# A change to a kernel

A Trainium2 kernel in raw Bass. Each change is traced through the code before it is run; then its result is given, and at the end why.

## The inputs

From the reference program:

~~~python
D_MODEL = 1024
BATCH = 1
SEQ = 256
DEPTH = 2
N_EVEN = (DEPTH + 1) // 2
N_ODD = DEPTH // 2
D_FF = 2816
NORM_EPS = 1e-6
ATTN_HEADS = 8
HEAD_DIM = 64
ATTN_WIDTH = ATTN_HEADS * HEAD_DIM
ROT_DIM = HEAD_DIM // 4
ROPE_THETA = 500000.0
MOBA_BLOCK = 256
MOBA_TOPK = 3
MOBA_Q_CHUNK = 32
LRU_WIDTH = 512
LRU_HEADS = 8
LRU_HEAD_DIM = LRU_WIDTH // LRU_HEADS
LRU_CONV = 4
LRU_C = 8.0
AB_IN = 3 * ATTN_WIDTH + 2 * LRU_WIDTH
AB_OUT = ATTN_WIDTH + LRU_WIDTH
SC_WIDTH = D_MODEL
SC_CONV = 3
DEPTH_2 = 1
GRID_W = 64
CTX_LEN = 256
MIX_WIDTH = D_MODEL
FOURIER_HEAD_DIM = 64
FOURIER_WIDTH = MIX_WIDTH // 4
FOURIER_HEADS = FOURIER_WIDTH // FOURIER_HEAD_DIM
SSD_WIDTH = MIX_WIDTH - FOURIER_WIDTH
SSD_HEAD_DIM = 64
SSD_HEADS = SSD_WIDTH // SSD_HEAD_DIM
SSD_GROUPS = 4
SSD_STATE = 128
GROUP_STATE = SSD_GROUPS * SSD_STATE
CONV_WIDTH = 3
CHUNK = 128
N_MOD = 9
MACARON_WEIGHT = 0.5
EPS = 1e-6
CONV_DIM = GROUP_STATE + SSD_WIDTH + GROUP_STATE
_drawn_inputs = setup_inputs
def setup_inputs(seed=0):
    out = dict(first_inputs(seed))
    for name, value in second_inputs(seed + 1).items():
        if name != "x":
            out[name + "_2"] = value
    return out
def setup_inputs(seed=0):
    import zlib
    import numpy as np
    out = dict(_drawn_inputs(seed))
    spreads = {}
    factors = {'lru_gate_a_b': 27.893,
     'lru_gate_x_b': 8.0,
     'ctx_2': 35.912,
     'ada_b_2': 3.429,
     'ffn1_norm_pre_2': 2.83,
     'ffn1_norm_post_2': 3.506,
     'conv_b_2': 8.0,
     'd_skip_2': 30.123,
     'ffn2_norm_pre_2': 3.141,
     'ffn2_norm_post_2': 3.976,
     'c_ctx_2': 4.283}
    for name, (base, spread) in spreads.items():
        noise = np.random.default_rng([zlib.crc32(name.encode()), seed]).standard_normal(out[name].shape)
        drawn = base * np.exp(spread * noise) if base else spread * noise
        out[name] = jnp.asarray(drawn.astype(out[name].dtype))
    for name, factor in factors.items():
        out[name] = (out[name] * factor).astype(out[name].dtype)
    return out
~~~

## The kernel

This version passes the check below. Parts that the changes do not touch are left out, as marked.

~~~python
from contextlib import ExitStack
import numpy as np
import concourse.bass as bass
from concourse import mybir
F32 = mybir.dt.float32
F32R = mybir.dt.float32r
ACT = mybir.ActivationFunctionType
ALU = mybir.AluOpType
AX = mybir.AxisListType
P = 128
D = 1024
KT = D // P
TOK = 256
TT = TOK // P
FF = 2816
FS = 256
STEPS = FF // FS
HEADS, HD = 8, 64
HALF_ROT = HD // 8
LRU_W = 512
LT = LRU_W // P
LRU_CONV = 4
LRU_C = 8.0
SC_CONV = 3
SSD_H, SSD_P = 12, 64
SSD_W = SSD_H * SSD_P
SSD_G = 4
GW = SSD_W // SSD_G
HPG = SSD_H // SSD_G
FOURIER = 256
XBC_T = (512 + SSD_W + 512) // P
CM_T, XS_T, BM_T = 0, 4, 10
NDT = 2 * SSD_H
N_MOD = 9
EPS = 1e-6
SLOT = 1024
RING = 8
RAW = 4
TAIL = 8
SLOTS_FFN = 6 * STEPS
ADA_N = N_MOD * D // P
ADA_Q = D // P
ADA_RING = 2
ADA_GROUP = ADA_N // 3
PHASES = [("ffn_0", SLOTS_FFN), ("ab", 28), ("ffn_1", SLOTS_FFN),
          ("ctx_ffn", SLOTS_FFN), ("ffn_2", SLOTS_FFN), ("ctx_mix", 11), ("sc", 32), ("ffn_3", SLOTS_FFN),
          ("ffn_4", SLOTS_FFN), ("ssd", 31), ("ffn_5", SLOTS_FFN)]
BASE, NSLOT = {}, 0
for _name, _n in PHASES:
# ... lines 50 to 106 left out
def build(nc, weights, ada_w, x_in, ctx_in, pre_rows, post_rows, small, mod, out):
    with ExitStack() as stack:
        def sb(name, shape, dt=F32):
            return stack.enter_context(nc.sbuf_tensor(name, shape, dt))
        def sem(name):
            return stack.enter_context(nc.semaphore(name))
# ... lines 113 to 127 left out
        ssq = sb("ssq", [P, 4, 2])
        ms = sb("ms", [P, 4])
        rstd = sb("rstd", [P, 4])
        neg_half = sb("neg_half", [P, 8])
# ... lines 132 to 150 left out
        junk = sb("junk", [P, 2, D // 2])
        dn = stack.enter_context(nc.psum_tensor("dn", [P, TT, D], F32))
        gu = stack.enter_context(nc.psum_tensor("gu", [P, TT, 512], F32))
# ... lines 154 to 188 left out
        cx = part(12828, 2, TOK + SC_CONV - 1)
        conv_y = [part(3612, KT // 2, TOK), part(11804, KT // 2, TOK)]
        xbc_of = [part(at, XBC_T, TOK) for at in (3612, 0)]
        bm_tok = part(1536, TT, 512)
        xs_tok = part(7196, TT, SSD_W)
        x_dt_ctx = [part(8732, TT, SSD_W), part(10268, TT, SSD_W)]
        dt_rows = act_tok[0:NDT, 0, :]
        select = actT_lo[:, 0, 0:SSD_H]
        unit, outside = actT_lo[:, 0, P:TOK], actT_lo[:, 1, :].rearrange("p (d c) -> p d c", d=2)
        log_rows = actT_hi[:, :, :].rearrange("p d l -> p (d l)")
        decays = part(3584, SSD_H, 2 * TOK)
        x_tok, y_acc = part(9728, TT, SSD_W), part(11264, TT, SSD_W)
        dft_l = part(9728, 2 * TT, TOK).rearrange("p (m t) l -> p m t l", m=2)
        dft_d, fourier_bd = part(10752, 2, P), part(11008, 2, P)
        x_far = [part(1024, SSD_W), part(1792, SSD_W)]
        dta_wide = part(12800, TT, 2 * P).rearrange("p t (d r) -> p t d r", d=2)
        half_cols = part(13312, XBC_T, 4)
        y_sum = part(3584, TT, SSD_W)
        f_mid = junk[:, :, :].rearrange("p m (f l) -> p m f l", f=2)
        f_T = silu
        f_out = junk[:, 0, :].rearrange("p (f l) -> p f l", f=2)
        cb_far = silu
        state1 = [v[:, 0:SSD_W] for v in (pre_row, shift_row)]
        exps = dt_tmp[:, 0:2, :].rearrange("p a b -> p (a b)")
        far_rate = dt_tmp[:, 4, 0:NDT]
        log_dt, shifts = dt_tmp[:, 2, :], dt_tmp[:, 3, :]
        logs = pcol[:, :, :].rearrange("p a b -> p (a b)")
        own, ends = (logs[:, q * 2 * NDT:(q + 1) * 2 * NDT].rearrange("p (a h) -> p a h", h=SSD_H)[:, 0:4:3, :] for q in range(2))
        u_tok = xn[:, :, 0:FOURIER]
        z_tok = xn[:, :, FOURIER:D]
        landed = [sem(f"landed_{r}") for r in range(RAW)]
        hi_ready, lo_ready, slot_used = sem("hi_ready"), sem("lo_ready"), sem("slot_used")
        consts, late_consts, c_loaded, ctx_loaded, stored = sem("consts"), sem("late_consts"), sem("c_loaded"), sem("ctx_loaded"), sem("stored")
        x_loaded = [sem(f"x_loaded_{t}") for t in range(TT)]
        row_pre, row_post, pre_mod, post_mod = sem("row_pre"), sem("row_post"), sem("pre_mod"), sem("post_mod")
        halves, ssd_consts, dn_scaled, x_scaled = sem("halves"), sem("ssd_consts"), sem("dn_scaled"), sem("x_scaled")
        bias_loaded, warm_ready = sem("bias_loaded"), sem("warm_ready")
        x_half, landed_half, hi_half, lo_half = sem("x_half"), sem("landed_half"), sem("hi_half"), sem("lo_half")
        ssq_ready, rstd_ready, x_new, xn_ready = sem("ssq_ready"), sem("rstd_ready"), sem("x_new"), sem("xn_ready")
# ... lines 228 to 233 left out
        ada_landed = [sem(f"ada_landed_{q}") for q in range(ADA_RING)]
        ada_used, mod_turned, mod_biased, ada_stored = sem("ada_used"), sem("mod_turned"), sem("mod_biased"), sem("ada_stored")
        mixT_psum, mix_hi, mix_lo = sem("mixT_psum"), sem("mix_hi"), sem("mix_lo")
        ab_evac, xc_ready, gates_done, gates_ready = sem("ab_evac"), sem("xc_ready"), sem("gates_done"), sem("gates_ready")
        lam_z, lam_exp, lru_c_ready = sem("lam_z"), sem("lam_exp"), sem("lru_c_ready")
        lru_tanh, lru_decay, lru_ratio, lru_root, rec_ready = sem("lru_tanh"), sem("lru_decay"), sem("lru_ratio"), sem("lru_root"), sem("rec_ready")
        roped, qkT_psum, qkT_hi, qkT_lo = sem("roped"), sem("qkT_psum"), sem("qkT_hi"), sem("qkT_lo")
        scores_done, masked_ready, exp_ready = sem("scores_done"), sem("masked_ready"), sem("exp_ready")
        expT_psum, expT_ready, attn_psum, attn_ready = sem("expT_psum"), sem("expT_ready"), sem("attn_psum"), sem("attn_ready")
        sc_gate, sc_mixed = sem("sc_gate"), sem("sc_mixed")
        dt_wide, dt_turned = sem("dt_wide"), sem("dt_turned")
        dt_z, dt_exp, dta_ready, a_exp = sem("dt_z"), sem("dt_exp"), sem("dta_ready"), sem("a_exp")
        p_psum, p_ready, p_arg, p_exp = sem("p_psum"), sem("p_ready"), sem("p_arg"), sem("p_exp")
        xbc_evac, conv_done, xbc_ready = sem("xbc_evac"), sem("conv_done"), sem("xbc_ready")
        tokT_psum, tok_ready, xdt_ready = sem("tokT_psum"), sem("tok_ready"), sem("xdt_ready")
        state_psum, state_ready, wide_ready = sem("state_psum"), sem("state_ready"), sem("wide_ready")
        state1_ready, far_ready, cb_far_ready = sem("state1_ready"), sem("far_ready"), sem("cb_far_ready")
        skip_ready, x_taken, shift_ready, y_taken = sem("skip_ready"), sem("x_taken"), sem("shift_ready"), sem("y_taken")
        four_psum, four_ready = sem("four_psum"), sem("four_ready")
        yoff_psum, yoff_used, ways_added, tanh_ready = sem("yoff_psum"), sem("yoff_used"), sem("ways_added"), sem("tanh_ready")
        state_tiles = sem("state_tiles")
        cb_psum = sem("cb_psum")
        rows_psum, dec_ready, g_ready, dt_log = sem("rows_psum"), sem("dec_ready"), sem("g_ready"), sem("dt_log")
        row_split_hi, row_split, y_gated = sem("row_split_hi"), sem("row_split"), sem("y_gated")
        y_psum, gsq_ready, gr_ready, y_ready = sem("y_psum"), sem("gsq_ready"), sem("gr_ready"), sem("y_ready")
        late_tiles = {"lru_cols": lru_cols, "rope": rope, "causal": causal, "sc_cols": sc_cols, "ssd_cols": ssd_cols,
                      "tri": tri, "gate_bd": gate_bd}
        ALL_LATE = 16 * (len(late_tiles) + 1)
        def stream_of(s):
            return ctx_x if s in CTX else x
        def dn_bank(b):
            return dn[:, b // 2, (b % 2) * 512:(b % 2) * 512 + 512]
        def any_bank(b):
            return dn_bank(b) if b < 4 else gu[:, b - 4, :] if b < 6 else tp[:, b - 6, :]
        def last_act(s, t):
            c = (slice(None), slice(0, 2), slice(t * P, (t + 1) * P))
            return (actT_hi[c], actT_lo[c]) if s + 1 in EARLY else (hT_hi[c], hT_lo[c])
# ... lines 271 to 342 left out
        def _(pe):
# ... lines 344 to 747 left out
                pe.wait_ge(xdt_ready, 2)
                for d in range(2):
                    for g in range(SSD_G):
                        for t in range(TT):
                            m = pe.matmul(dn[:, d, g * 256:g * 256 + GW], bm_tok[:, t, g * P:(g + 1) * P],
                                          x_dt_ctx[d][:, t, g * GW:(g + 1) * GW], start=t == 0, stop=t == 1)
                    m.then_inc(state_psum, 1)
            def ssd(s, n0):
                xbc = xbc_of[1]
                def x_slot(u, q):
                    col_slot(n0 + 9 + 2 * u + q, xbc_bank(1, u)[:, q * TOK:(q + 1) * TOK])
                def state_slot(u):
                    if u > X_UNITS:
                        pe.wait_ge(conv_done, XBC_BEFORE[1] + u - 3)
                    col_slot(n0 + 9 + X_UNITS + u, xbc_bank(1, u)[:, 0:TOK])
                def fourier_tokens():
                    pe.wait_ge(wide_ready, 4)
                    pe.wait_ge(ssd_consts, 16 * 4)
                    for m_ in range(2):
                        for ft in range(2):
                            for st in range(TT):
                                m = pe.matmul(gu[:, m_, ft * TOK:(ft + 1) * TOK], u_tok[:, st, ft * P:(ft + 1) * P],
                                              dft_l[:, m_, st, :], start=st == 0, stop=st == 1)
                    m.then_inc(four_psum, 1)
                def fourier_channels():
                    pe.wait_ge(four_ready, 1)
                    for ft in range(2):
                        for m_ in range(2):
                            m = pe.matmul(gu[:, 0, ft * TOK:(ft + 1) * TOK], dft_d[:, m_, :], f_mid[:, m_, ft, :],
                                          start=m_ == 0, stop=m_ == 1)
                    m.then_inc(four_psum, 1)
                def fourier_mixed():
                    pe.wait_ge(four_ready, 2)
                    for ft in range(2):
                        m = pe.matmul(gu[:, 1, ft * TOK:(ft + 1) * TOK], fourier_bd[:, ft, :], f_T[:, ft, :],
                                      start=True, stop=True)
                    m.then_inc(four_psum, 1)
                def differences(r):
                    if r == 0:
                        pe.wait_ge(row_split, 1)
                        pe.wait_ge(p_ready, 2)
                    elif r == 1:
                        pe.wait_ge(four_ready, 3)
                    elif r < 4:
                        pe.wait_ge(dec_ready, 2 * (r - 1))
                    else:
                        pe.wait_ge(x_taken, r - 3)
                    for q in range(2):
                        h, bank = 2 * r + q, rows_bank(r)[:, q, :]
# ... lines 797 to 805 left out
                def correlations(g):
# ... lines 807 to 812 left out
                    for st in range(TT):
                        m = pe.matmul(tp[:, 0, st * TOK:(st + 1) * TOK], xbc[:, BM_T + g, st * P:(st + 1) * P],
# ... lines 815 to 917 left out
        def _(act):
            def copy(o, i, done, **kw):
                act.activation(o, i, ACT.Copy, **kw).then_inc(done, 1)
            def first_upper():
                for kk, (there, done) in enumerate(((landed_half, hi_half), (landed[0], hi_ready))):
                    act.wait_ge(there, 16)
                    copy(w_hi[:, 0, half_of(kk)], raw[:, 0, half_of(kk)], done, scale=pre_cols[:, kk:kk + 1])
            def upper(n):
# ... lines 926 to 930 left out
                if n in FIRST_K:
                    for kk, done in enumerate((hi_half, hi_ready)):
                        k, c = FIRST_K[n] + kk, half_of(kk)
                        copy(w_hi[:, n % RING, c], raw[:, n % RAW, c], done, scale=pre_cols[:, k:k + 1])
                    return
                copy(w_hi[:, n % RING, :], raw[:, n % RAW, :], hi_ready)
            def after_slots(n, count):
                for q in range(count):
                    upper(n + q + RING)
            def square(kind, s, t, half, i, scale):
# ... lines 941 to 944 left out
                act.activation(junk[:, half, :], i, ACT.Square, scale=scale,
                               accum_out=ssq[:, c, half:half + 1]).then_inc(ssq_ready, 1)
# ... lines 947 to 964 left out
            def in_half_upper(s, t, half):
                act.wait_ge(hT_psum, 2 * (TT * s + t) + half + 1)
                copy(hT_hi[:, 4 * half:4 * half + 4, t * P:(t + 1) * P],
# ... lines 968 to 1005 left out
            def ffn(s, n0):
                end = LAST[s] - TAIL
                def act_upper(j):
                    act.wait_ge(actT_psum, TURN_N[s, j, None])
                    copy(actT_hi[:, :, :], tp[:, 0, :].rearrange("p (k c) -> p k c", k=2), actT_hi_ready)
                def half_upper(j, t):
                    o = last_act(s, t)[0] if j else actT_hi[:, :, t * P:(t + 1) * P]
                    act.wait_ge(actT_psum, TURN_N[s, j, t])
                    copy(o, half_turned(j, t).rearrange("p (k c) -> p k c", k=2), actT_hi_ready)
                def gate(t, bank):
                    act.activation(silu[:, t, :], gu[:, bank, 0:FS], ACT.Silu,
                                   scale=1.0 if s else rstd[:, t:t + 1]).then_inc(silu_ready, 1)
                def first_opening():
                    act.wait_ge(first_tok, FIRST_N["open", 0, 0])
                    act.wait_ge(rstd_ready, NORM_N["pre", 0, 1])
# ... lines 1021 to 1086 left out
            def ab(s, n0):
                def taken(which, t):
                    copy(qk[:, t, which * HEADS:(which + 1) * HEADS, :], gu[:, which, :].rearrange("p (h d) -> p h d", h=HEADS),
# ... lines 1090 to 1092 left out
                def lru_taken(pair):
                    act.wait_ge(slot_used, n0 + 10 + 2 * pair)
                    copy(lx[:, pair_of(pair), LRU_CONV - 1:], lru_bank(pair), ab_evac)
                def qk_upper(p):
                    act.wait_ge(qkT_psum, p + 1)
                    copy(actT_hi[:, :, :], tp[:, 0, :].rearrange("p (a c) -> p a c", a=2), qkT_hi)
# ... lines 1099 to 1113 left out
                def exp_taken(h):
                    act.wait_ge(expT_psum, h + 1)
                    copy(expT[h], exp_bank(h), expT_ready)
# ... lines 1117 to 1119 left out
                def attn_upper(t):
                    act.wait_ge(mixT_psum, t + 1)
                    copy(hT_hi[:, 0:4, t * P:(t + 1) * P], tp[:, t, :].rearrange("p (k c) -> p k c", k=4), mix_hi)
# ... lines 1123 to 1152 left out
                for t in range(TT):
                    copy(vtok[:, t, :], dn[:, 1, t * 512:(t + 1) * 512], ab_evac)
# ... lines 1155 to 1168 left out
                copy(actT_hi[:, :, :], gelu[:, 0:2, :], mix_hi)
# ... lines 1170 to 1173 left out
                copy(hT_hi[:, 6:8, :], gelu[:, 2:4, :], mix_hi)
# ... lines 1175 to 1179 left out
            def sc(s, n0):
                for i in range(KT):
# ... lines 1182 to 1184 left out
                    copy(cgate[:, i % 2, :], sc_bank(3 * i), sc_gate)
# ... lines 1186 to 1191 left out
                    if i == 4:
                        act.wait_ge(sc_mixed, 4)
                        copy(mixed_to(0)[0], conv_y[0][:, 0:2, :], mix_hi)
                    after_slots(n0 + 3 * i, 3 if i < KT - 1 else 2)
                act.wait_ge(slot_used, n0 + 3 * KT)
                for q in range(1, 4):
                    act.wait_ge(sc_mixed, 4 * q + 4)
                    copy(mixed_to(q)[0], conv_y[q // 2][:, 2 * (q % 2):2 * (q % 2) + 2, :], mix_hi)
                after_slots(n0 + 3 * KT - 1, 1)
                closing(s)
            def dt_turning(turn, n):
                act.wait_ge(slot_used, n + 1)
                copy(dt_rows, tp[0:NDT, 0, 0:TOK], dt_wide)
# ... lines 1205 to 1207 left out
            def centre(turn, u, last):
                act.wait_ge(slot_used, last + 1)
                for q, i in enumerate(XBC_UNITS[turn][u]):
                    o, src = xbc_of[turn][:, i, :], xbc_bank(turn, u)[:, q * TOK:(q + 1) * TOK]
                    if turn and u < TANH_UNITS:
                        m = act.activation(o, src, ACT.Identity, bias=half_cols[:, i, 3:4], scale=half_cols[:, i, 1:2])
                    else:
                        m = act.activation(o, src, ACT.Copy, scale=ssd_cols[:, i, 1:2])
                m.then_inc(xbc_evac, 1)
# ... lines 1217 to 1221 left out
            def ctx_mix(s, n0):
# ... lines 1223 to 1228 left out
                for p in range(5):
# ... lines 1230 to 1236 left out
                    centre(0, p, n + 1)
                    if p == 4:
                        act.wait_ge(p_psum, 1)
                        copy(logs, log_bank(0), p_ready)
# ... lines 1241 to 1246 left out
            def context_x_tokens():
                act.wait_ge(tokT_psum, 1)
                for t in range(TT):
                    copy(xs_tok[:, t, :], x_cols[:, t * SSD_W:(t + 1) * SSD_W], tok_ready)
            def context_b_tokens():
                act.wait_ge(tokT_psum, 2)
                for t, bank in enumerate((x_cols[:, TT * SSD_W:], x_cols[:, 0:512])):
                    copy(bm_tok[:, t, :], bank, tok_ready)
            def context_states():
                for d in range(2):
                    act.wait_ge(state_psum, d + 1)
                    copy(state0[:, d, :, :], dn[:, d, :].rearrange("p (g c) -> p g c", g=SSD_G)[:, :, 0:GW], state_ready)
            def ssd(s, n0):
                def taken(group, t):
                    if group == 0:
                        act.activation(u_tok[:, t, :], gu[:, 0, 0:FOURIER], ACT.Copy)
# ... lines 1263 to 1286 left out
                def x_taken_from(t):
                    act.wait_ge(tokT_psum, 2 + t + 1)
                    copy(x_tok[:, t, :], tok_bank(t), x_taken)
                def cb_taken(g):
# ... lines 1291 to 1293 left out
                    copy(cb_far[:, g % 2, :], tp[:, 0, P:3 * P], cb_far_ready)
# ... lines 1295 to 1298 left out
                        m = act.activation(y_acc[:, t, c], y_sum[:, t, c], ACT.Square, scale=GW ** -0.5,
                                           accum_out=gstat[:, 0, TT * g + t:TT * g + t + 1])
                    m.then_inc(gsq_ready, 1)
                def normed(g):
                    act.wait_ge(gr_ready, g + 1)
                    for t in range(TT):
                        c = slice(g * GW, (g + 1) * GW)
                        m = act.activation(y_sum[:, t, c], y_sum[:, t, c], ACT.Copy, scale=gstat[:, 2, TT * g + t:TT * g + t + 1])
                    m.then_inc(y_ready, 1)
                def y_upper(b):
                    act.wait_ge(mixT_psum, 2 + b + 1)
                    for i in (2 * b, 2 * b + 1):
                        m = act.activation(hT_hi[:, 2 + i, :], y_turned_at(i), ACT.Copy, scale=ssd_norm[:, i:i + 1])
                    m.then_inc(mix_hi, 1)
                dt0, x0, s0 = n0 + 8, n0 + 9, n0 + 15
                opening(s, n0, taken, lambda t: None)
                dt_turning(1, dt0)
                after_slots(dt0, 1)
                dt_exponential(1)
                after_slots(x0, 1)
                act.wait_ge(four_psum, 1)
                copy(f_mid[:, :, :, :], gu[:, :, :].rearrange("p m (f c) -> p m f c", f=2), four_ready)
                act.wait_ge(dt_log, 1)
                act.activation(log_dt, log_dt, ACT.Ln).then_inc(dt_log, 1)
                centre(1, 0, x0 + 1)
                act.wait_ge(four_psum, 2)
                copy(f_T[:, :, :], gu[:, 0, :].rearrange("p (f c) -> p f c", f=2), four_ready)
                after_slots(x0 + 1, 2)
                act.wait_ge(p_psum, 2)
                copy(logs, log_bank(1), p_ready)
                copy(log_rows, tp[:, 1, :], row_split_hi)
                act.wait_ge(four_psum, 3)
                copy(f_out, gu[:, 1, :].rearrange("p (f c) -> p f c", f=2), four_ready)
                tanh(0)
                centre(1, 1, x0 + 3)
                after_slots(x0 + 3, 1)
                act.wait_ge(shift_ready, 1)
                decay(0)
                act.wait_ge(p_arg, 2)
                act.activation(exps[:, 2 * NDT:3 * NDT], exps[:, 2 * NDT:3 * NDT], ACT.Exp).then_inc(p_exp, 1)
                act.activation(exps[:, 3 * NDT:4 * NDT].rearrange("p (d h) -> p d h", d=2), ends, ACT.Exp).then_inc(p_exp, 1)
                act.activation(exps[:, 0:2 * NDT], logs[:, 0:2 * NDT], ACT.Exp).then_inc(p_exp, 1)
                after_slots(x0 + 4, 1)
                decay(1)
                tanh(1)
                centre(1, 2, x0 + 5)
                after_slots(x0 + 5, 1)
# ... lines 1346 to 1348 left out
                centre(1, 3, s0)
                after_slots(s0, 1)
                centre(1, 4, s0 + 1)
                after_slots(s0 + 1, 1)
# ... lines 1353 to 1356 left out
                centre(1, 5, s0 + 2)
                after_slots(s0 + 2, 1)
                decay(4)
                centre(1, 6, s0 + 3)
                after_slots(s0 + 3, 1)
                decay(5)
                cb_taken(0)
                copy(actT_hi[:, :, :], f_out, mix_hi)
                silu_tile(5)
                silu_tile(6)
                centre(1, 7, s0 + 4)
                after_slots(s0 + 4, 1)
                cb_taken(1)
                centre(1, 8, s0 + 5)
                after_slots(s0 + 5, 1)
# ... lines 1372 to 1375 left out
                centre(1, 9, s0 + 6)
                cb_taken(2)
                after_slots(s0 + 6, 1)
# ... lines 1379 to 1381 left out
                centre(1, 10, s0 + 7)
                after_slots(s0 + 7, 1)
# ... lines 1384 to 1395 left out
            act.activation(silu[:, 0, 0:8], neg_half[:], ACT.Silu)
# ... lines 1397 to 1411 left out
        def _(dve):
            steps = [0]
            def then(ins):
                steps[0] += 1
                ins.then_inc(dve_step, 1)
                dve.wait_ge(dve_step, steps[0])
            def rest(n):
# ... lines 1419 to 1421 left out
                if n in FIRST_K:
                    for kk, (there, done) in enumerate(((hi_half, lo_half), (hi_ready, lo_ready))):
                        k, c = FIRST_K[n] + kk, half_of(kk)
                        dve.wait_ge(there, n + 1 if kk else FIRST_KS[n])
                        dve.scalar_tensor_tensor(w_lo[:, r, c], raw[:, n % RAW, c], pre_cols[:, k:k + 1],
                                                 w_hi[:, r, c].bitcast(F32), ALU.mult, ALU.subtract).then_inc(done, 1)
                    return
                dve.wait_ge(hi_ready, n + 1)
                dve.tensor_tensor(w_lo[:, r, :], raw[:, n % RAW, :], w_hi[:, r, :].bitcast(F32),
                                  ALU.subtract).then_inc(lo_ready, 1)
            def after_slots(n, count):
                for q in range(count):
                    rest(n + q + RING)
            def lower(o, i, hi, done):
                dve.tensor_tensor(o, i, hi.bitcast(F32), ALU.subtract).then_inc(done, 1)
# ... lines 1437 to 1445 left out
            def added(s, t, parts=1):
                dve.wait_ge(dn_scaled, 2 * (X_NEW_N[s] - TT + t + 1))
                dve.wait_ge(rstd_ready, NORM_N["post", s, t])
                for q in range(parts):
                    c = slice(q * D // parts, (q + 1) * D // parts)
                    xt = stream_of(s)[:, t, c]
                    dve.scalar_tensor_tensor(xt, xn[:, t, c], rstd[:, 2 + t:3 + t], xt, ALU.mult, ALU.add).then_inc(x_new, 1)
# ... lines 1453 to 1457 left out
            def normalised(s, t):
# ... lines 1459 to 1464 left out
                dve.wait_ge(rstd_ready, NORM_N["pre", s, t])
                dve.scalar_tensor_tensor(xn[:, t, :], i, rstd[:, t:t + 1], row[:], ALU.mult,
                                         ALU.add if s in MOD else ALU.mult).then_inc(xn_ready, 1)
# ... lines 1468 to 1517 left out
            def log1p(tiles):
                u, s1, s2, acc = tiles
                then(dve.tensor_scalar(s1, u, 2.0, None, ALU.add))
                then(dve.reciprocal(s2, s1))
                then(dve.tensor_tensor(s1, u, s2, ALU.mult))
                then(dve.tensor_tensor(s2, s1, s1, ALU.mult))
                then(dve.tensor_scalar(acc, s2, 1.0 / 17, None, ALU.mult))
                for k in range(15, 2, -2):
                    then(dve.scalar_tensor_tensor(acc, acc, 1.0 / k, s2, ALU.add, ALU.mult))
                then(dve.scalar_tensor_tensor(acc, acc, 1.0, s1, ALU.add, ALU.mult))
            def ada_sums(i):
# ... lines 1529 to 1533 left out
                for v in rows:
                    m = dve.tensor_tensor_reduce(ada_out[:, v, :], w, c_row[:, v, :], 1.0, 0.0, ALU.mult, ALU.add, mod_cols[:, i, v:v + 1])
                m.then_inc(ada_used, 1)
            def mod_rows(group):
# ... lines 1538 to 1541 left out
                dve.tensor_tensor(mod_t, tp[0:2 * ADA_GROUP, 1, 0:P], ada_bias[:, group, :], ALU.add).then_inc(mod_biased, 1)
            def decay_rates():
                dve.wait_ge(lam_exp, 1)
                log1p([lru_tmp[:, q, :] for q in (1, 2, 3, 4)])
                then(dve.tensor_scalar(lru_tmp[:, 5, :], lru_tmp[:, 0, :], 0.0, None, ALU.max))
                then(dve.scalar_tensor_tensor(lru_tmp[:, 5, :], lru_tmp[:, 4, :], 2.0, lru_tmp[:, 5, :], ALU.mult, ALU.add))
                dve.tensor_scalar(lru_tmp[:, 6, :], lru_tmp[:, 5, :], LRU_C, None, ALU.mult)
                dve.tensor_scalar(lru_tmp[:, 7, :], lru_tmp[:, 5, :], -LRU_C, None, ALU.mult).then_inc(lru_c_ready, 1)
            def ffn(s, n0):
# ... lines 1551 to 1559 left out
                def gated(j, t, bank):
# ... lines 1561 to 1563 left out
                    else:
                        dve.scalar_tensor_tensor(act_tok[:, t, :], gu[:, bank, FS:512], rstd[:, t:t + 1], silu[:, t, :],
# ... lines 1566 to 1587 left out
                for j in range(2, STEPS - 1):
# ... lines 1589 to 1597 left out
                    if s == 0 and j == 5:
                        dve.wait_ge(late_consts, ALL_LATE)
                        then(dve.tensor_scalar(lru_tmp[:, 0, :], lru_cols[:, :, 7], -1.0, None, ALU.mult))
# ... lines 1601 to 1638 left out
            def ab(s, n0):
                def rotated(t):
# ... lines 1641 to 1648 left out
                    then(m)
                    dve.tensor_tensor(half[0], tmp[0][0], tmp[1][1], ALU.subtract)
                    dve.tensor_tensor(half[1], tmp[1][0], tmp[0][1], ALU.add).then_inc(roped, 1)
                def convolved(pair):
                    dve.wait_ge(ab_evac, 5 + pair)
                    for j in range(LRU_CONV):
                        for i in range(2 * pair, 2 * pair + 2):
                            src, w = lx[:, i, j:j + TOK], lru_cols[:, i, j:j + 1]
                            if j == 0:
                                m = dve.tensor_scalar(xc[:, i, :], src, w, lru_cols[:, i, 4:5], ALU.mult, ALU.add)
                            else:
                                m = dve.scalar_tensor_tensor(xc[:, i, :], src, w, xc[:, i, :], ALU.mult, ALU.add)
                        if j < LRU_CONV - 1:
                            then(m)
# ... lines 1663 to 1667 left out
                def maximum(h):
# ... lines 1669 to 1671 left out
                    for t, c in enumerate((slice(0, P), slice(P, 3 * P))):
                        dve.tensor_tensor_reduce(masked[h % 4][:, c], gu[:, h % 2, c], causal[:, c], 1.0, -3.0e38,
                                                 ALU.add, ALU.max, soft[:, 0, h, t:t + 1]).then_inc(masked_ready, 1)
# ... lines 1675 to 1704 left out
                then(dve.tensor_tensor(igate[:, :, :], igate[:, :, :], xc[:, :, :], ALU.mult))
# ... lines 1706 to 1708 left out
                then(dve.tensor_tensor(rgate[:, :, :], decay[:, :, :], decay[:, :, :], ALU.mult))
                dve.scalar_tensor_tensor(th[:, :, :], rgate[:, :, :], 1.0, th[:, :, :], ALU.add, ALU.mult).then_inc(lru_ratio, 1)
# ... lines 1711 to 1717 left out
                then(dve.tensor_tensor(igate[:, :, :], igate[:, :, :], th[:, :, :], ALU.mult))
                for i in range(LT):
                    m = dve.tensor_tensor_scan(rgate[:, i, :], decay[:, i, :], igate[:, i, :], 0.0, ALU.mult, ALU.add)
                then(m)
                recurrent(0)
                dve.wait_ge(exp_ready, HEADS)
                then(dve.reciprocal(soft[:, 3, :, :], soft[:, 2, :, :]))
# ... lines 1725 to 1739 left out
            def sc(s, n0):
# ... lines 1741 to 1745 left out
                then(dve.tensor_tensor(exp_p[:, :, :], exp_p[:, :, :], dt[:, :, :], ALU.mult))
                then(dve.memset(cx[:, :, 0:SC_CONV - 1], 0.0))
                for i in range(KT):
# ... lines 1749 to 1754 left out
                    for j in range(SC_CONV):
                        src, w = cx[:, i % 2, j:j + TOK], sc_cols[:, i, j:j + 1]
                        if j == 0:
                            then(dve.tensor_scalar(y, src, w, None, ALU.mult))
                        else:
                            then(dve.scalar_tensor_tensor(y, src, w, y, ALU.mult, ALU.add))
# ... lines 1761 to 1776 left out
            def dt_biased(turn):
                z, u, s1, s2, acc, mz, both = dt_parts()
                dve.wait_ge(dt_turned, turn + 1)
                then(dve.tensor_tensor(both(z), both(tp[:, 0, TOK:TOK + TT * NDT]),
                                       ssd_rows[:, 0:NDT].unsqueeze(1).broadcast_to([P, TT, NDT]), ALU.add))
                then(dve.tensor_scalar(u, z, -1.0, None, ALU.mult))
                dve.tensor_tensor(u, z, u, ALU.min).then_inc(dt_z, 1)
                then(dve.tensor_scalar(mz, z, 0.0, None, ALU.max))
            def dt_softplus(turn):
# ... lines 1786 to 1788 left out
                then(dve.scalar_tensor_tensor(both(dt[:, :, :].rearrange("p t h -> p (t h)")), both(acc), 2.0, both(mz), ALU.mult, ALU.add))
# ... lines 1790 to 1795 left out
            def tapped(turn, u):
                cols = half_cols if turn and u < TANH_UNITS else ssd_cols
                dve.wait_ge(xbc_evac, XBC_BEFORE[turn] + u + 1)
                for j, o, v in ((0, slice(1, TOK), slice(0, TOK - 1)), (2, slice(0, TOK - 1), slice(1, TOK))):
                    for q, i in enumerate(XBC_UNITS[turn][u]):
                        y = xbc_of[turn][:, i, o]
                        src = xbc_bank(turn, u)[:, q * TOK + v.start:q * TOK + v.stop]
                        m = dve.scalar_tensor_tensor(y, src, cols[:, i, j:j + 1], y, ALU.mult, ALU.add)
                    if j == 0:
                        then(m)
# ... lines 1806 to 1813 left out
            def ctx_mix(s, n0):
                dve.wait_ge(a_exp, 1)
                then(dve.tensor_scalar(neg_a[:], neg_a[:], -1.0, None, ALU.mult))
# ... lines 1817 to 1826 left out
                            for t in range(TT):
                                dve.wait_ge(hT_hi_ready, 2 * TT * SC + TT * half + t + 1)
                                in_half_lower(SC, t, half)
                    tapped(0, p)
                    after_slots(n0 + 2 + 2 * p, 1)
                dve.wait_ge(p_ready, 1)
                then(dve.tensor_tensor(exp_p[:, :, :], pcol[:, TT:2 * TT, :], pcol[:, 0:TT, :], ALU.subtract))
                for d in range(2):
                    c = slice(d * SSD_H, (d + 1) * SSD_H)
                    m = dve.tensor_tensor(exp_p[:, d, c], exp_p[:, d, c], pcol[:, TT + 1 - d, c], ALU.add)
                m.then_inc(p_arg, 1)
            def ssd(s, n0):
                def selected():
                    a, b = ident[:, 0:SSD_H], ident[:, LOW_ROW:LOW_ROW + SSD_H]
                    dve.tensor_tensor(select, a, b, ALU.add)
                    dve.tensor_scalar(unit, ident[:], 1.0, None, ALU.mult)
                    dve.tensor_scalar(outside, tri[:, :, 0, 0:P], -1.0, 1.0e30, ALU.add, ALU.mult)
                    dve.tensor_scalar(half_cols, ssd_cols[:, :, :], 0.5, None, ALU.mult).then_inc(halves, 1)
                    then(dve.memset(dta_wide, 0.0))
                def rows_lower():
                    c = slice(LOW_ROW, LOW_ROW + SSD_H)
                    dve.wait_ge(row_split_hi, 1)
                    lower(log_rows[c], tp[c, 1, :], log_rows[c], row_split)
                def gated_tiles(u):
                    dve.wait_ge(tanh_ready, u + 1)
                    for q, i in enumerate(XBC_UNITS[1][u]):
                        y = xbc_of[1][:, i, :]
                        m = dve.scalar_tensor_tensor(y, act_tok[:, (q if u < X_UNITS else u) % 2, :], 1.0, y, ALU.add, ALU.mult)
                    m.then_inc(xbc_ready, 1)
                def both_ways(g):
                    heads = slice(g * HPG, (g + 1) * HPG)
                    dve.wait_ge(dec_ready, (g + 1) * HPG)
                    o = decays[:, heads, 0:TOK]
                    dve.tensor_tensor(o, o, decays[:, heads, TOK:2 * TOK], ALU.add).then_inc(ways_added, 1)
                def weighted(g):
                    heads = slice(g * HPG, (g + 1) * HPG)
                    dve.wait_ge(cb_far_ready, g + 1)
                    dve.wait_ge(ways_added, g + 1)
# ... lines 1865 to 1867 left out
                def far_scaled(g):
# ... lines 1869 to 1872 left out
                    for d in range(2):
                        for t in range(TT):
                            for j in range(HPG):
# ... lines 1876 to 1878 left out
                                m = dve.scalar_tensor_tensor(acc, gu[:, t, c:c + SSD_P], exps[:, w:w + 1], acc, ALU.mult, ALU.add)
                            if d:
                                m.then_inc(yoff_used, 1)
                        if d == 0:
                            then(m)
                def y_added(g):
                    c = slice(g * GW, (g + 1) * GW)
                    dve.wait_ge(yoff_used, TT * (g + 1))
                    dve.wait_ge(y_psum, g + 1)
                    dve.tensor_tensor(y_sum[:, :, c], y_bank(), y_acc[:, :, c], ALU.add).then_inc(y_taken, 1)
                    dve.wait_ge(y_taken, g + 1)
                    dve.tensor_tensor(y_sum[:, :, c], y_sum[:, :, c], z_tok[:, :, c], ALU.mult).then_inc(y_gated, 1)
                def y_lower(b):
                    dve.wait_ge(mix_hi, MIX0["ssd"] + 2 + b)
                    for i in (2 * b, 2 * b + 1):
                        m = dve.scalar_tensor_tensor(hT_lo[:, 2 + i, :], y_turned_at(i), ssd_norm[:, i:i + 1],
                                                     hT_hi[:, 2 + i, :].bitcast(F32), ALU.mult, ALU.subtract)
                    m.then_inc(mix_lo, 1)
                dt0, x0, s0 = n0 + 8, n0 + 9, n0 + 15
                opening(s, n0, lambda group, t: None, lambda t: None, lambda q: None)
                dt_biased(1)
                selected()
                after_slots(dt0, 1)
                dt_softplus(1)
                dve.wait_ge(dta_ready, 2)
                dve.tensor_scalar(log_dt, dt[:, :, :].rearrange("p t h -> p (t h)"), 1.0e-37, None, ALU.max).then_inc(dt_log, 1)
                after_slots(x0, 1)
                tapped(1, 0)
                after_slots(x0 + 1, 1)
                rows_lower()
                dve.wait_ge(p_ready, 2)
                dve.wait_ge(dt_log, 2)
                dve.tensor_tensor(shifts, log_dt, logs[:, 0:2 * NDT], ALU.subtract).then_inc(shift_ready, 1)
                dve.tensor_tensor(exps[:, 2 * NDT:3 * NDT].rearrange("p (d h) -> p d h", d=2), ends, own, ALU.subtract).then_inc(p_arg, 1)
                after_slots(x0 + 2, 1)
                gated_tiles(0)
                tapped(1, 1)
                after_slots(x0 + 3, 2)
                gated_tiles(1)
                tapped(1, 2)
                both_ways(0)
                after_slots(x0 + 5, 1)
                gated_tiles(2)
                both_ways(1)
                tapped(1, 3)
                after_slots(s0, 1)
                tapped(1, 4)
                after_slots(s0 + 1, 1)
                gated_tiles(3)
                gated_tiles(4)
                tapped(1, 5)
                after_slots(s0 + 2, 1)
                both_ways(2)
                tapped(1, 6)
                weighted(0)
                after_slots(s0 + 3, 1)
                dve.wait_ge(mix_hi, MIX0["ssd"] + 1)
                lower(actT_lo[:, :, :], f_out, actT_hi[:, :, :], mix_lo)
                tapped(1, 7)
                far_scaled(0)
                after_slots(s0 + 4, 1)
                y_added(0)
                weighted(1)
                tapped(1, 8)
                after_slots(s0 + 5, 1)
                far_scaled(1)
                both_ways(3)
                y_added(1)
                tapped(1, 9)
                weighted(2)
                after_slots(s0 + 6, 1)
                tapped(1, 10)
                far_scaled(2)
                y_added(2)
                weighted(3)
                far_scaled(3)
                y_lower(0)
                y_added(3)
                y_lower(1)
                after_slots(s0 + 7, 1)
                y_lower(2)
                dve.wait_ge(row_pre, PRE_DMA_N[s + 1])
                dve.scalar_tensor_tensor(pre_row[:], mod_row[:], 1.0, pre_row[:], ALU.add, ALU.mult).then_inc(pre_mod, 1)
                closing(s)
            dve.memset(neg_half[:], -0.5).then_inc(halves, 1)
# ... lines 1964 to 1973 left out
                rest(n)
            for s, name in enumerate(SUB):
                {"ctx_mix": ctx_mix, "ab": ab, "sc": sc, "ssd": ssd}.get(name, ffn)(s, BASE[name])
        @block.gpsimd
        def _(pool):
            steps = [0]
            def then(ins):
                steps[0] += 1
                ins.then_inc(pool_step, 1)
                pool.wait_ge(pool_step, steps[0])
            def inverse_root(kind, s, t):
                eps = EPS / 0.25 if kind == "post" and s in FFNS else EPS
                c = slice(t + (2 if kind == "post" else 0), t + (2 if kind == "post" else 0) + 1)
                pool.wait_ge(ssq_ready, 2 * NORM_N[kind, s, t] - 1)
                pool.tensor_scalar(ms[:, c], ssq[:, c, 0], eps, None, ALU.add).then_inc(pool_step, 1)
                pool.wait_ge(ssq_ready, 2 * NORM_N[kind, s, t])
                steps[0] += 1
                pool.wait_ge(pool_step, steps[0])
                then(pool.tensor_tensor(ms[:, c], ms[:, c], ssq[:, c, 1], ALU.add))
                pool.tensor_tensor(rstd[:, c], ms[:, c], neg_half[:, 0:1], ALU.pow).then_inc(rstd_ready, 1)
            def mod_vector(v, q):
                return mod[q * ADA_Q:(q + 1) * ADA_Q, v, :].partition_broadcast(P)
            def by_tile(row):
                return row[:].rearrange("p (i j) -> p i j", i=ADA_Q)
            def rows_load(s):
                pool.dma_start(pre_row[:], pre_rows[s, :].partition_broadcast(P)).then_inc(row_pre, 16)
                if s in MOD:
                    v, shift, scale, _ = MOD[s]
                    pool.dma_start(by_tile(shift_row), mod_vector(v, shift)).then_inc(row_pre, 16)
                    pool.dma_start(by_tile(mod_row), mod_vector(v, scale)).then_inc(row_pre, 16)
            def rows_scaled(s):
                if s in MOD:
                    pool.wait_ge(row_pre, PRE_DMA_N[s])
                    then(pool.tensor_scalar(mod_row[:], mod_row[:], 1.0, None, ALU.add))
                    pool.tensor_tensor(pre_row[:], pre_row[:], mod_row[:], ALU.mult).then_inc(pre_mod, 1)
                    pool.wait_ge(pre_mod, PRE_MOD_N[s])
            def rows_in(s):
                rows_load(s)
                rows_scaled(s)
            def later_states():
                pool.wait_ge(p_exp, 3)
                for d in range(2):
                    w = exps[:, 3 * NDT + d * SSD_H:3 * NDT + (d + 1) * SSD_H].unsqueeze(2).broadcast_to([P, SSD_H, SSD_P])
                    if d == 0:
                        then(pool.tensor_tensor(far_rate.rearrange("p (d h) -> p d h", d=2), exps[:, 2 * NDT:3 * NDT].rearrange("p (d h) -> p d h", d=2),
# ... lines 2019 to 2044 left out
            for s, name in enumerate(SUB):
# ... lines 2046 to 2066 left out
                if name == "ffn_4":
                    pool.wait_ge(slot_used, BASE[name] + 30)
                    for tile_name, tile in (("dft_l", dft_l), ("dft_d", dft_d), ("fourier_bd", fourier_bd)):
# ... lines 2070 to 2074 left out
                if name == "ssd":
                    later_states()
                    far_inputs()
                    for g in range(SSD_G):
# ... lines 2079 to 2083 left out
                        then(pool.tensor_scalar(gstat[:, 1, c], gstat[:, 0, c], EPS, None, ALU.add))
                        pool.tensor_tensor(gstat[:, 2, c], gstat[:, 1, c], neg_half[:, 0:TT], ALU.pow).then_inc(gr_ready, 1)
# ... lines 2086 to 2116 left out
def kernel(x, ffn1_w_gate, ffn1_w_up, ffn1_w_down, ffn2_w_gate, ffn2_w_up, ffn2_w_down, norm_pre,
# ... lines 2118 to 2167 left out
    small_arrays = {
# ... lines 2169 to 2176 left out
        "dft_l": np.stack([by_tile(np.cos(turn_l) / 16), by_tile(np.sin(turn_l) / 16)], axis=1),
        "dft_d": np.stack([np.kron(np.eye(2), np.cos(turn_d) / 8), np.kron(np.eye(2), -np.sin(turn_d) / 8)], axis=1),
# ... lines 2179 to 2191 left out
    mod = nc.dram_tensor("mod", [ADA_N, 2, P], F32, kind="Internal").ap()
# ... lines 2193 to 2198 left out
~~~

## The check

Each version is built for the chip and then run in the instruction-level simulator with its race detector on. The run must end, and the outputs must be finite and agree with the reference within bounds. A version can fail by a data race, a semaphore race, a deadlock, NaN or inf, wrong values, a read of memory that it has not written, or a refusal by the build. The simulator fills memory that was never written with NaN and refuses most reads of bytes that still belong to an earlier tile.

## Change 1, to the kernel above

~~~diff
--- before.py
+++ after.py
@@ -1989,8 +1989,7 @@
                 pool.wait_ge(ssq_ready, 2 * NORM_N[kind, s, t])
                 steps[0] += 1
                 pool.wait_ge(pool_step, steps[0])
-                then(pool.tensor_tensor(ms[:, c], ms[:, c], ssq[:, c, 1], ALU.add))
-                pool.tensor_tensor(rstd[:, c], ms[:, c], neg_half[:, 0:1], ALU.pow).then_inc(rstd_ready, 1)
+                pool.tensor_scalar(rstd[:, c], ssq[:, c, 1], ms[:, c], -0.5, ALU.add, ALU.pow).then_inc(rstd_ready, 1)
             def mod_vector(v, q):
                 return mod[q * ADA_Q:(q + 1) * ADA_Q, v, :].partition_broadcast(P)
             def by_tile(row):
~~~

### Trace

1. The diff has one hunk, inside `inverse_root` on the Pool queue. It removes a `tensor_tensor` add into `ms[:, c]` with its `then` (one `pool_step` increment and wait), and a `tensor_tensor` pow that read `neg_half[:, 0:1]`. It adds one `tensor_scalar` writing `rstd[:, c]` from `ssq[:, c, 1]`, with scalars `ms[:, c]` and -0.5 and ops add, pow. `rstd_ready` keeps its increment of 1. Buffers touched: `ms` [P,4], `ssq` [P,4,2], `rstd` [P,4]. No PSUM is used.

2. Shapes. For pre, t=0, `c` is slice(0,1). For post, t=1, it is slice(3,4). `ms[:, c]` and `rstd[:, c]` are [128,1]. `ssq[:, c, 1]` keeps the slice and drops the last axis, so it is [128,1] at element 2c+1 of the row. The pointer scalar is one fp32 per partition, and all columns lie inside their tensors.

3. Arithmetic. The old result was (ssq0 + eps + ssq1)^-0.5. The new one computes ssq1 + ms, with ms = ssq0 + eps, then raises it to -0.5. The order is in0 op0 scalar1, then op1 scalar2, as in `dve.tensor_scalar(outside, tri[...], -1.0, 1.0e30, ALU.add, ALU.mult)`. Add is commutative, so the base is unchanged. The two operands are sums of squares and eps is positive, so the base is positive and pow gives no NaN. The exponent was -0.5 from `dve.memset(neg_half[:], -0.5)` and is the same immediate now.

4. Does the new read of `ms` see the first write? On the first call steps[0] is 0. The eps add increments `pool_step` to 1, then `steps[0] += 1` gives 1 and `pool.wait_ge(pool_step, 1)` stands before the new instruction. On a second consecutive call the count becomes 2 and the wait is for 2. The same holds for any starting count k: one increment, then a wait for k+1. The Trainium skill's GPSIMD engine reference says a semaphore wait gates on completion with writes landed in SBUF, so the scalar is not stale.

5. Does losing one `then` leave a count off? The removed `then` added 1 to the Python count and 1 to `pool_step` together. Later `then` calls derive targets from `steps[0]`, so both sides fall by 1 per call. A foreign wait on `pool_step` with a fixed number appears in no printed line.

6. Is the second half of `ssq` ready? ACT writes it through `accum_out=ssq[:, c, half:half + 1]` with `ssq_ready`. The wait for 2 * NORM_N remains before the new instruction. For norm number 1 the waits are 1 then 2; for number 5 they are 9 then 10.

7. Who may overwrite `ssq` afterwards? The old reader finished before pow issued, and pow signalled `rstd_ready`. Now the reader itself signals `rstd_ready` on completion. Any ACT write ordered behind that signal is still behind the read. The guards in `square` are among the omitted lines, but this signal promises the same thing as before.

8. Reuse of `ms[:, c]`. The next eps add at the same column follows a read by the last instruction of the earlier call, formerly pow and now `tensor_scalar`. The `ssq_ready` wait of the next call stands before that add, as before the change. Between calls with t=0 and t=1 the columns differ.

9. The readers of `rstd`, such as `gate` with `scale=rstd[:, t:t + 1]` and `normalised`, wait on `rstd_ready`. It rises by exactly 1 per call as before, so thresholds from `NORM_N` hold.

10. `neg_half` is no longer read here, though the `gstat` pow and the ACT Silu still read it. The diff removes no wait on `halves`.

11. Is the operand form legal on Pool? All operands are fp32 SBUF. Pool already runs `tensor_scalar` with add, and pow through `tensor_tensor`. A pointer scalar with an immediate, and pow as the second op of a Pool `tensor_scalar`, are new. The `gstat` path also keeps add EPS and pow in two instructions, which could hint at a builder restriction. The Trainium skill does not say whether Pool's `tensor_scalar` takes pow. This question stays open as a risk of refusal.

12. Weighing: ordering, counts, shapes and values all hold. The riskiest new access is the scalar read of `ms[:, c]`, closed by `pool.wait_ge(pool_step, steps[0])`. The leftover doubt is a build refusal of pow in this form, with no printed line establishing it. The forecast is a pass, with refusal as the main alternative.

Verdict before the run: it passes the check (chance of passing: 62 in 100).

### Result

The version was refused by the build.

~~~text
AssertionError: tensor_scalar on nc.gpsimd: op0=add and op1=pow must each be one of bypass, add, subtract, mult, max, min, is_equal, is_gt, is_ge, is_le, is_lt, the Pool engine's TENSOR_SCALAR op set (neuron-cc: NCC_IXCG966 "Instruction engine check failed (Pool)"; a bit-vector op pair is a Vector-engine-only form there, NCC_IBIR766). not_equal and the bit-vector ops run on nc.vector.tensor_scalar; divide, pow, mod and abs_max on neither engine's tensor_scalar
  line 1977, in build: @block.gpsimd
  line 2043, in _: pre_roots(0)
  line 2038, in pre_roots: inverse_root("pre", s, t)
  line 1992, in inverse_root: pool.tensor_scalar(rstd[:, c], ssq[:, c, 1], ms[:, c], -0.5, ALU.add, ALU.pow).then_inc(rstd_ready, 1)
~~~

## Trying a fix

Step 11 raised this refusal: the `ALU.pow` in the new `tensor_scalar` writing `rstd[:, c]` is the message's `op1=pow`; `op0=add` is admitted. Pow must return to `tensor_tensor`. Fusing the two adds instead still removes one Pool instruction and one `pool_step` increment per norm.

~~~diff
--- before.py
+++ after.py
@@ -1985,10 +1985,7 @@
                 eps = EPS / 0.25 if kind == "post" and s in FFNS else EPS
                 c = slice(t + (2 if kind == "post" else 0), t + (2 if kind == "post" else 0) + 1)
-                pool.wait_ge(ssq_ready, 2 * NORM_N[kind, s, t] - 1)
-                pool.tensor_scalar(ms[:, c], ssq[:, c, 0], eps, None, ALU.add).then_inc(pool_step, 1)
                 pool.wait_ge(ssq_ready, 2 * NORM_N[kind, s, t])
-                steps[0] += 1
-                pool.wait_ge(pool_step, steps[0])
-                pool.tensor_scalar(rstd[:, c], ssq[:, c, 1], ms[:, c], -0.5, ALU.add, ALU.pow).then_inc(rstd_ready, 1)
+                then(pool.tensor_scalar(ms[:, c], ssq[:, c, 0], ssq[:, c, 1], eps, ALU.add, ALU.add))
+                pool.tensor_tensor(rstd[:, c], ms[:, c], neg_half[:, 0:1], ALU.pow).then_inc(rstd_ready, 1)
             def mod_vector(v, q):
                 return mod[q * ADA_Q:(q + 1) * ADA_Q, v, :].partition_broadcast(P)
~~~

Both ops of the new `tensor_scalar` are add, which the message admits, and pow runs in the `tensor_tensor` form that passed before. The later `ssq_ready` wait covers both halves, `then` orders `ms` before pow, and `rstd_ready` still rises by 1 per call. The sum changes only in rounding order. The remaining risk is a refusal of the pointer scalar on Pool, or a semaphore order that rested on the dropped early wait. A pass is likely. Chance of passing: 86 in 100.

The patched version passed the check.

The run confirms that the build admits a Pool `tensor_scalar` with a pointer scalar, an immediate and two adds; it was not run on a chip. The patch cures the fault for the check. It gives up the fused pow and the early eps add between the two `ssq_ready` waits. The message bars pow from `tensor_scalar`. The `gstat` pow needs no mending.

## Why change 1 failed

The message states the deciding rule: both ops of a Pool `tensor_scalar` must belong to the set that it lists, and pow does not. The refusal comes while the instruction is built, so semaphores and timing play no part. Before the change, the pow was a `tensor_tensor` with its exponent in `neg_half`, a form that builds.

On a chip. The build refuses this version, so no program exists and nothing reaches a chip.

The trace in hindsight. Step 11 named the right suspicion, that pow as second op of a Pool `tensor_scalar` is new, then left it open, and step 12 ranked it below a pass. The assumption was that a form with no printed prohibition is more likely legal. The printed code pointed the other way: the Pool pow in `inverse_root` and the one for `gstat` both go through `tensor_tensor` with `neg_half`, a tensor of constants filled by `dve.memset(neg_half[:], -0.5)`. For `gstat`, `tensor_scalar` does the EPS add alone. A tensor of exponents is evidence against the immediate form, although the op list itself comes from the message.

Step 11 also doubted a pointer scalar with an immediate; the patched version uses that pair with two adds and builds. Step 3 used a Vector line, `dve.tensor_scalar(outside, ...)`, for the operand order; it says nothing of which ops Pool accepts.

The patched version keeps the one `rstd_ready` increment of step 9 and passes. Step 4's argument for the scalar read of `ms[:, c]` was not tested: change 1 never ran, and the patched version no longer reads `ms` as a scalar.

To carry over. When a change writes a Pool `tensor_scalar`, check both of its ops against the set that Pool's `tensor_scalar` accepts; pow is outside it although Pool's `tensor_tensor` pow builds. By the message, the Vector engine's `tensor_scalar` does not take pow either. A constant tensor used as an exponent at each such place is a sign of this limit.
